# A change to a kernel

A Trainium2 kernel in raw Bass. Each change is traced through the code before it is run; then its result is given, and at the end why.

## The inputs

From the reference program:

~~~python
D_MODEL = 1024
BATCH = 1
SEQ = 512
DEPTH = 2
HEAD_DIM = 64
D_MIX = D_MODEL
N_HEADS_FOX = D_MIX // (2 * HEAD_DIM)
N_HEADS_DIL = D_MIX // (2 * HEAD_DIM)
D_FOX = N_HEADS_FOX * HEAD_DIM
D_DIL = N_HEADS_DIL * HEAD_DIM
N_IN = 4 * D_FOX + N_HEADS_FOX + 4 * D_DIL
PLE_DIM = 256
ROPE_THETA = 500000.0
ROPE_DIM = HEAD_DIM // 4
DILATED_PATTERNS = ((128, 1), (512, 4), (2048, 16))
BLOCK = 128
EPS = 1e-6
NEG = -1e30
FORGET_BIAS_INIT = 3.0
CHUNK = 64
N_MEM = 256
D_MIX_2 = D_MODEL
D_A = D_MIX_2 // 2
D_B = D_MIX_2 - D_A
HGRN_KDIM = 128
HGRN_HEADS = D_A // HGRN_KDIM
HGRN_VDIM = D_A // HGRN_HEADS
POOL_WINDOWS = (2, 4, 8, 16)
POOL_GROUPS = len(POOL_WINDOWS)
POOL_CH = D_B // POOL_GROUPS
D_IN = 4 * D_A + D_B
D_FF = ((8 * D_MODEL // 3) + 127) // 128 * 128
XA_HEADS = 4
XA_HEAD_DIM = D_MODEL // XA_HEADS
_drawn_inputs = setup_inputs
def setup_inputs(seed=0):
    out = dict(first_inputs(seed))
    for name, value in second_inputs(seed + 1).items():
        if name != "x":
            out[name + "_2"] = value
    return out
def setup_inputs(seed=0):
    import zlib
    import numpy as np
    out = dict(_drawn_inputs(seed))
    spreads = {}
    factors = {'b_f': 40.952,
     'qk_norm_g': 3.672,
     'ple_norm_g': 3.472,
     'xa_norm_2': 5.451,
     'mem_norm_2': 3.752}
    for name, (base, spread) in spreads.items():
        noise = np.random.default_rng([zlib.crc32(name.encode()), seed]).standard_normal(out[name].shape)
        drawn = base * np.exp(spread * noise) if base else spread * noise
        out[name] = __import__('jax').numpy.asarray(drawn.astype(out[name].dtype))
    for name, factor in factors.items():
        out[name] = (out[name] * factor).astype(out[name].dtype)
    return out
~~~

## The kernel

This version passes the check below. Parts that the changes do not touch are left out, as marked.

~~~python
from contextlib import ExitStack
import numpy as np
import concourse.bass as bass
from concourse import mybir
F32 = mybir.dt.float32
F32R = mybir.dt.float32r
I32 = mybir.dt.int32
U8 = mybir.dt.uint8
ALU = mybir.AluOpType
ACT = mybir.ActivationFunctionType
AX = mybir.AxisListType
P = 128
DEPTH = 2
SEQ = 512
NT = SEQ // P
D = 1024
KD = D // P
EPS = 1e-6
# ... lines 19 to 27 left out
MT = NMEM // P
DFF = 2816
DA = 512
HH = 4
# ... lines 32 to 34 left out
BLK = 2048
# ... lines 36 to 40 left out
SOFF = (S0, S1, S2, S3)
PTOFF = (0, 512, 1024, 896)
SUMS_BANK = 7
def constants():
# ... lines 45 to 55 left out
    ident = np.eye(P, dtype=np.float32)
# ... lines 57 to 70 left out
    after = (s > t).astype(np.float32)
# ... lines 72 to 84 left out
        self.sem, self.base = sem, base
    def at(self, n):
        return self.sem, self.base + n
# ... lines 88 to 114 left out
    def scalar(self, act):
        pass
    def vector(self, dve):
        pass
# ... lines 119 to 122 left out
def refine(dve, mean, root, scratch):
    dve.scalar_tensor_tensor(scratch, root, -0.5, root, ALU.mult, ALU.mult)
    dve.drain()
    dve.tensor_tensor(scratch, scratch, mean, ALU.mult)
    dve.drain()
    return dve.scalar_tensor_tensor(root, scratch, 1.5, root, ALU.add, ALU.mult)
class Weights:
    def __init__(self, sig, raw, hi, lo, dram):
        self.raw, self.hi, self.lo, self.dram = raw, hi, lo, dram
        self.loaded = [sig(f"w_loaded{i}", 0) for i in range(2)]
        self.hi_done, self.lo_done, self.used = sig("w_hi_done", 0), sig("w_lo_done", 0), sig("w_used", 0)
        self.next, self.hi_next, self.lo_next = 0, 0, 0
# ... lines 135 to 137 left out
    def load_piece(self, sp, j):
        part = slice(j * 512, (j + 1) * 512)
        sp.dma_start(self.raw[0][:, part], self.dram[0][:, part]).then_inc(self.piece_loaded[j].sem, 16)
        self.next = 1
    def piece_split_hi(self, act, j):
        part = slice(j * 512, (j + 1) * 512)
        act.wait_ge(*self.piece_loaded[j].at(16))
        act.activation(self.hi[0][:, part], self.raw[0][:, part], ACT.Copy)\
           .then_inc((self.piece_hi if j < 3 else self.hi_done).sem, 1)
        self.hi_next = 1
    def piece_split_lo(self, dve, j):
        part = slice(j * 512, (j + 1) * 512)
        dve.wait_ge(*(self.piece_hi.at(j + 1) if j < 3 else self.hi_done.at(1)))
        i = dve.tensor_tensor(self.lo[0][:, part], self.raw[0][:, part], self.hi[0][:, part], ALU.subtract)
        i.then_inc((self.piece_lo if j < 3 else self.lo_done).sem, 1)
        self.lo_next = 1
# ... lines 154 to 158 left out
    def load_upto(self, sp, end):
        for g in range(self.next, min(end, BLOCKS)):
            if g >= 2:
                sp.wait_ge(*self.lo_done.at(g - 1))
            sp.dma_start(self.raw[g % 2][:], self.dram[g]).then_inc(self.loaded[g % 2].sem, 16)
        self.next = max(self.next, min(end, BLOCKS))
    def split_hi(self, act, g):
        if g >= BLOCKS or g < self.hi_next:
            return
        assert g == self.hi_next, g
        self.hi_next += 1
        act.wait_ge(*self.loaded[g % 2].at(16 * (g // 2 + g % 2)))
        if g >= 2:
            act.wait_ge(*self.used.at(g - 1))
        act.activation(self.hi[g % 2][:], self.raw[g % 2][:], ACT.Copy).then_inc(self.hi_done.sem, 1)
    def split_lo(self, dve, g):
        if g >= BLOCKS or g < self.lo_next:
            return
        assert g == self.lo_next, g
# ... lines 178 to 183 stand in the diff
        eng.wait_ge(*self.used.at(g + 1))
    def part(self, g, a, n):
        return self.hi[g % 2][:, a:a + n], self.lo[g % 2][:, a:a + n]
def split_products(pe, out, still, moving, first, last):
    (sh, sl), (mh, ml) = still, moving
    pe.matmul(out, sh, mh, start=first, stop=False)
    pe.matmul(out, sh, ml, start=False, stop=False)
    return pe.matmul(out, sl, mh, start=False, stop=last)
def tokens_block(pe, w, g, u, half, outs, nt=NT, ready=None, before=None):
    w.ready(pe, g)
    order = [(j, t) for j in range(4) for t in range(nt)] if ready else [(j, t) for t in range(nt) for j in range(4)]
    for j, t in order:
# ... lines 196 to 201 left out
    last.then_inc(w.used.sem, 1)
def features_block(pe, w, g, u, outs, ready=None, chunk_done=None, hooks={}):
# ... lines 204 to 212 left out
    last.then_inc(w.used.sem, 1)
class Feed:
    def __init__(self, sig, k, u=None, gain=None, opening=False):
        self.k, self.u, self.gain = k, u, gain
        self.x = sig("x_done", 0 if opening else KD)
        self.hi, self.lo = (sig(n, KD if u else 0) for n in ("u_hi", "u_lo"))
        self.squared, self.summed = sig("x_squared", KD), sig("x_summed", KD - 1)
    def split_hi(self, act, c):
        act.wait_ge(*self.x.at(c + 1))
        act.activation(self.u[0][:, c, :], self.k.XT[:, c, :], ACT.Copy, scale=self.gain(c)).then_inc(self.hi.sem, 1)
# ... lines 223 to 232 left out
    def split_lo(self, dve, c):
        dve.wait_ge(*self.hi.at(c + 1))
        dve.scalar_tensor_tensor(self.u[1][:, c, :], self.k.XT[:, c, :], self.gain(c), self.u[0][:, c, :],
                                 ALU.mult, ALU.subtract).then_inc(self.lo.sem, 1)
# ... lines 237 to 243 left out
    def ready(self, pe, k):
        pe.wait_ge(*self.lo.at(k + 1))
class RowNorm:
    def __init__(self, sig, k, feed, bank=7, along=True, row_bank=None):
        self.k, self.feed, self.bank = k, feed, bank
        self.row_bank = bank if row_bank is None else row_bank
        self.summed, self.mean_ready, self.root_ready, self.ready = (
            sig(f"rows_{n}", 1) for n in ("summed", "mean", "root", "ready"))
        self.turned, self.row_ready = (sig(f"rows_{n}", 1 if along else 0) for n in ("turned", "row"))
# ... lines 253 to 258 left out
    def mean(self, dve):
# ... lines 260 to 263 left out
        dve.reciprocal(k.rt[:], k.sums[:]).then_inc(self.mean_ready.sem, 1)
    def root(self, act):
        act.wait_ge(*self.mean_ready.at(1))
        act.activation(self.k.rt[:], self.k.rt[:], ACT.Sqrt).then_inc(self.root_ready.sem, 1)
    def refine(self, dve):
        k = self.k
        dve.wait_ge(*self.root_ready.at(1))
        refine(dve, k.sums[:], k.rt[:], k.scratch[:])
        dve.drain()
        dve.tensor_scalar(k.nrt[:], k.rt[:], -1.0, None, ALU.mult).then_inc(self.ready.sem, 1)
    def turn(self, pe):
        k = self.k
        pe.wait_ge(*self.ready.at(1))
        for t in range(NT):
            i = pe.transpose(k.PS[:, self.row_bank, t * P:(t + 1) * P], k.rt[:, t:t + 1].to_broadcast([P, P]), k.ident)
        i.then_inc(self.turned.sem, 1)
# ... lines 280 to 282 left out
class Opening(Stage):
    def __init__(self, sig, k, m, feed, ins):
        self.k, self.m, self.feed, self.ins = k, m, feed, ins
# ... lines 286 to 301 left out
        sp.dma_start(k.ident[:], ins["ident"]).then_inc(self.ident_arrived.sem, 16)
# ... lines 303 to 309 left out
    def scalar(self, act):
        k, m, feed = self.k, self.m, self.feed
        for c in range(KD):
# ... lines 313 to 317 left out
            act.activation(feed.u[0][:, c, :], k.XT[:, c, :], ACT.Copy, scale=feed.gain(c)).then_inc(feed.hi.sem, 1)
# ... lines 319 to 326 left out
    def vector(self, dve):
        k, m, feed = self.k, self.m, self.feed
        dve.memset(k.ones[:], 1.0)
        for c in range(KD):
            if c < 4:
                k.w.piece_split_lo(dve, c)
            feed.split_lo(dve, c)
        k.w.split_lo(dve, 1)
        for c in range(KD):
            feed.total(dve, c)
        dve.wait_ge(*self.fa_hi.at(1))
        dve.tensor_tensor(m.fa_both[:, :, NH:2 * NH], m.fa_raw[:], m.fa_both[:, :, 0:NH], ALU.subtract).then_inc(self.fa_lo.sem, 1)
# ... lines 339 to 341 left out
    def scalar(self, act):
        m = self.m
        act.wait_ge(*self.angles.at(2))
        act.activation(m.cos[:], m.red[:], ACT.Sin)
        act.activation(m.sin[:], m.ang[:], ACT.Sin)
# ... lines 347 to 371 left out
class Residual(Stage):
    def __init__(self, sig, k, g0, u, feed, ready, aside=None, banks=(4, 5, 6, 7)):
        self.k, self.g0, self.u, self.feed, self.u_ready, self.aside, self.banks = k, g0, u, feed, ready, aside, banks
        self.first_done, self.turn, self.begun = sig("res_first", 3), None, 0
    def bank(self, c):
        return self.k.PS[:, self.banks[c] if c < 4 else c, :]
    def begin(self, pe, c):
        assert c == self.begun
        self.begun += 1
# ... lines 381 to 383 left out
        for f in range(2):
            i = split_products(pe, self.bank(f), self.k.w.part(self.g0, c * 256 + f * P, P), [x[:, c, :] for x in self.u],
# ... lines 386 to 415 stand in the diff
                self.feed.split_hi(act, c)
                self.feed.square(act, c)
# ... lines 418 to 424 stand in the diff
                if c % 2 == 0 and b:
                    dve.wait_ge(*self.first_done.at(b))
                else:
                    k.w.wait_used(dve, self.g0 + b)
                dve.tensor_tensor(k.XT[:, c, :], self.bank(c), k.XT[:, c, :], ALU.add).then_inc(feed.x.sem, 1)
                feed.split_lo(dve, c)
# ... lines 431 to 478 stand in the diff
    def __getitem__(self, at):
        return (self.first if at[1] < NT else self.rest)[at]
class HeadScores:
    def __init__(self, sig, k, m, mask):
        self.PS, self.m, self.mask = k.PS, m, mask
        self.scored, self.shifted, self.exped, self.turned = (
            sig(f"att_{n}", t) for n, t in (("scored", NH), ("shifted", NH), ("exped", NH * NT), ("turned", NH)))
        self.tops = sig("att_tops", NH)
        self.at = [k.PS[:, 1, 384:512], k.PS[:, 2, 0:256], k.PS[:, 1, 0:384], k.PS[:, 0, 0:512]]
# ... lines 488 to 494 left out
    def add_mask(self, dve, h):
        m = self.m
        dve.wait_ge(*self.scored.at(h + 1))
        if h >= 2:
            dve.wait_ge(*self.turned.at(h - 1))
# ... lines 500 to 508 left out
    def exps(self, act, h):
        m = self.m
        act.wait_ge(*self.shifted.at(h + 1))
        for t in range(NT):
            part = m.S[h % 2][:, SOFF[t]:SOFF[t] + (t + 1) * P]
            act.activation(part, part, ACT.Exp, bias=m.nmax[h % 2][:, t:t + 1],
                           accum_out=m.psum[h % 4][:, t:t + 1]).then_inc(self.exped.sem, 1)
# ... lines 516 to 525 left out
class PairScores:
    def __init__(self, sig, k, m, mask):
        self.PS, self.m, self.mask = k.PS, m, mask
        self.scored, self.shifted, self.exped, self.turned = (
            sig(f"att_{n}", t) for n, t in (("scored", NH), ("shifted", NH), ("exped", NH * NT), ("turned", NH)))
        self.tops = sig("att_tops", NH // 2)
    def at(self, odd, t):
        bank, a = ((2, 384), (0, 0), (2, 0), (0, 0))[t]
        return self.PS[:, bank + odd, a:a + (t + 1) * P]
# ... lines 535 to 555 left out
    def mask_tops(self, dve, pair):
        dve.wait_ge(*self.scored.at(2 * pair + 1))
        if pair >= 2:
            dve.wait_ge(*self.turned.at(2 * pair - 2))
# ... lines 560 to 570 left out
    def exps(self, act, h):
        m = self.m
        act.wait_ge(*self.shifted.at(h + 1))
        for t in range(NT):
            part = m.SP[h % 4][:, SOFF[t]:SOFF[t] + (t + 1) * P]
# ... lines 576 to 595 left out
class HeadsProjection(Stage):
    def __init__(self, sig, k, m, g0, u, layer, dilated, scores, opening, rows=None, u_ready=None, mixed=None, rows_free=None):
        self.k, self.m, self.g0, self.u, self.layer, self.dilated = k, m, g0, u, layer, dilated
        self.scores, self.opening, self.rows, self.u_ready, self.mixed, self.rows_free = scores, opening, rows, u_ready, mixed, rows_free
        self.z_out, self.sq_done, self.mean_ready = sig("heads_z_out", 2 * NT), sig("heads_sq_done", 2), sig("heads_mean_ready", 2)
        self.rstd_ready, self.normed, self.turned = sig("heads_rstd_ready", 2), sig("heads_normed", 2), sig("heads_turned", 2)
# ... lines 602 to 627 left out
    def heads(self, j, odd):
# ... lines 629 to 634 left out
    def scalar(self, act):
        k, m, w, g0 = self.k, self.m, self.k.w, self.g0
# ... lines 637 to 648 left out
        def root(j):
            act.wait_ge(*self.mean_ready.at(j + 1))
            act.activation(m.rstd[:], m.rstd[:], ACT.Sqrt).then_inc(self.rstd_ready.sem, 1)
        def even_heads(j):
            act.wait_ge(*self.turned.at(j + 1))
            dst, src = self.heads(j, 0)
# ... lines 655 to 707 left out
    def vector(self, dve):
        k, m, w, g0 = self.k, self.m, self.k.w, self.g0
# ... lines 710 to 717 left out
        def norm(j):
# ... lines 719 to 741 left out
        def odd_heads(j):
            dve.wait_ge(*self.turned.at(j + 1))
            dst, src = self.heads(j, 1)
# ... lines 745 to 791 left out
    def tensor(self, pe):
        k, m, w, g0, u = self.k, self.m, self.k.w, self.g0, self.u
        def turn(j):
            pe.wait_ge(*self.normed.at(j + 1))
            for pair in range(NH // 2):
                for t in range(NT):
                    a = t * NH * HEAD + pair * P
                    i = pe.transpose(k.PS[:, pair, t * P:(t + 1) * P], m.zn[j][:, a:a + P], k.ident)
            i.then_inc(self.turned.sem, 1)
        def project(part, half, bank, before=None):
# ... lines 802 to 875 left out
class Attention(Stage):
# ... lines 877 to 879 left out
        self.out_done, self.mixed = sig("att_out", PAIRS), sig("att_mixed", PAIRS)
        self.inverse, self.spread, self.weighed = sig("att_inverse", PAIRS), sig("att_spread", PAIRS), sig("att_weighed", PAIRS)
        self.widened = sig("att_widened", PAIRS)
        self.hi, self.lo = sig("mix_hi", PAIRS), sig("mix_lo", PAIRS)
    def copy_act(self, act, h):
# ... lines 885 to 887 left out
        banks = self.COPIED[h % 2]
        flat = self.k.PS[:, self.TURNED:self.TURNED + banks, :].rearrange("p a n -> p (a n)")
        act.activation(self.m.PT[h % self.BUFFERS][:, 0:512 * banks], flat, ACT.Copy).then_inc(self.pt_act.sem, 1)
    def copy_dve(self, dve, h):
# ... lines 892 to 894 left out
        banks = self.COPIED[h % 2]
# ... lines 896 to 898 left out
    def invert(self, dve, pair):
        dve.wait_ge(*self.scores.exped.at(NT * (2 * pair + 2)))
        for odd in range(2):
            i = dve.reciprocal(self.m.rinv[pair % 2][:, :, odd], self.m.psum[(2 * pair + odd) % 4][:])
        i.then_inc(self.inverse.sem, 1)
# ... lines 904 to 938 left out
    def hi_of(self, act, pair):
        act.wait_ge(*self.mixed.at(pair + 1))
        act.activation(self.dest[0][:, self.first + pair, :], self.m.o[pair % 2][:], ACT.Copy).then_inc(self.hi.sem, 1)
    def lo_of(self, dve, pair):
        dve.wait_ge(*self.hi.at(pair + 1))
        dve.tensor_tensor(self.dest[1][:, self.first + pair, :], self.m.o[pair % 2][:], self.dest[0][:, self.first + pair, :],
                          ALU.subtract).then_inc(self.lo.sem, 1)
    def turn(self, pe, h):
        pe.wait_ge(*self.scores.exped.at(NT * (h + 1)))
        if h >= 1:
            pe.wait_ge(*self.pt_act.at(h))
            pe.wait_ge(*self.pt_dve.at(h))
        flat = self.k.PS[:, self.TURNED:self.TURNED + 3, :].rearrange("p a n -> p (a n)")
        for j in range(NT):
            for t in range(j, NT):
                a = PTOFF[j] + (t - j) * P
                i = pe.transpose(flat[:, a:a + P], self.S(h)[:, SOFF[t] + j * P:SOFF[t] + (j + 1) * P], self.k.ident)
        i.then_inc(self.scores.turned.sem, 1)
class HeadsAttention(Attention):
    TURNED, SPREAD, BUFFERS, COPIED = 3, 6, 2, (1, 1)
    def S(self, h):
        return self.m.S[h % 2]
    def scalar(self, act):
        for pair in range(PAIRS):
            a, b = 2 * pair, 2 * pair + 1
            self.scores.exps(act, b)
            self.copy_act(act, a)
            if pair == 0:
                self.proj.silu(act, 3)
            else:
                self.hi_of(act, pair - 1)
            self.copy_act(act, b)
            if pair < PAIRS - 1:
                self.scores.exps(act, a + 2)
        self.hi_of(act, PAIRS - 1)
# ... lines 974 to 1017 left out
class PairAttention(Attention):
    TURNED, SPREAD, BUFFERS, COPIED = 4, 7, 3, (2, 1)
    def S(self, h):
        return self.m.SP[h % 4]
    def scalar(self, act):
        m = self.m
        for pair in range(PAIRS):
            a, b = 2 * pair, 2 * pair + 1
            self.copy_act(act, a)
            if pair == 0:
                self.proj.silu(act, 3)
                act.activation(m.fetched[:], self.k.ones[:], ACT.Exp)
            self.copy_act(act, b)
            if pair < PAIRS - 1:
                self.scores.exps(act, a + 2)
                self.scores.exps(act, b + 2)
            if pair:
                self.hi_of(act, pair - 1)
        self.hi_of(act, PAIRS - 1)
# ... lines 1037 to 1107 left out
        self.arrived, self.hi, self.lo = sig("p_arrived", 16), sig("p_hi", 1), sig("p_lo", 1)
# ... lines 1109 to 1112 left out
    def split_hi(self, act):
        act.wait_ge(*self.arrived.at(16))
        act.activation(self.m.p_hi[:], self.m.p_raw[:], ACT.Copy).then_inc(self.hi.sem, 1)
    def split_lo(self, dve):
        dve.wait_ge(*self.hi.at(1))
        dve.tensor_tensor(self.m.p_lo[:], self.m.p_raw[:], self.m.p_hi[:], ALU.subtract).then_inc(self.lo.sem, 1)
    def sync(self, sp):
        self.k.w.load_upto(sp, self.g + 3)
    def scalar(self, act):
        m = self.m
        self.k.w.split_hi(act, self.g + 1)
        for pair in range(4):
            if pair < 3:
                act.wait_ge(*self.pair_done.at(pair + 1))
            else:
                self.k.w.wait_used(act, self.g)
            b = 2 * (pair % 2)
            act.activation(m.ple[:, 2 * pair:2 * pair + 2, :], self.k.PS[:, b:b + 2, :], ACT.Copy).then_inc(self.copied.sem, 1)
    def vector(self, dve):
        self.k.w.split_lo(dve, self.g + 1)
# ... lines 1133 to 1146 left out
        self.k, self.m, self.g0, self.u, self.feed, self.u_ready, self.rows = k, m, g0, u, feed, u_ready, rows
        self.first_done, self.scaled, self.sig_done = sig("res_first", 4), sig("gate_scaled", KD), sig("gate_sig", KD)
    def sync(self, sp):
        self.k.w.load_upto(sp, self.g0 + 6)
    def scalar(self, act):
        k = self.k
        self.rows.root(act)
        for b in range(4):
            k.w.split_hi(act, self.g0 + b + 1)
            if b == 0:
                self.rows.row(act)
            for c in (2 * b, 2 * b + 1):
                if c == KD - 1:
                    k.w.split_hi(act, self.g0 + 5)
                act.wait_ge(*self.scaled.at(c + 1))
                act.activation(self.m.sig[c % 2][:], self.m.sig[c % 2][:], ACT.Sigmoid).then_inc(self.sig_done.sem, 1)
                self.feed.split_hi(act, c)
                self.feed.square(act, c)
    def vector(self, dve):
        k, m, feed = self.k, self.m, self.feed
# ... lines 1167 to 1200 left out
    def __init__(self, sig, k, m, g0, u, u_ready, rows, feed, aside=None):
        self.k, self.m, self.g0, self.u, self.u_ready, self.rows, self.feed, self.aside = k, m, g0, u, u_ready, rows, feed, aside
# ... lines 1203 to 1222 left out
        k, m, w, feed = self.k, self.m, self.k.w, self.feed
# ... lines 1224 to 1260 left out
        k, m, w, feed = self.k, self.m, self.k.w, self.feed
# ... lines 1262 to 1375 left out
        self.arrived, self.masks_arrived, self.ready = sig("tables2_arrived", 16), sig("masks_arrived", 16), sig("masks_ready", 1)
# ... lines 1377 to 1386 left out
        self.k, self.m, self.g0, self.u, self.layer, self.u_ready, self.rows, self.ins, self.tables = (
            k, m, g0, u, layer, u_ready, rows, ins, tables)
# ... lines 1389 to 1393 left out
        self.lf, self.pooled, self.pool_copied = sig("mixer_lf", 1), sig("mixer_pooled", 4), sig("mixer_pool_copied", 4)
# ... lines 1395 to 1407 left out
        k, m, w, g0 = self.k, self.m, self.k.w, self.g0
# ... lines 1409 to 1455 left out
        k, m, w, g0 = self.k, self.m, self.k.w, self.g0
# ... lines 1457 to 1466 left out
        for part in (l0, l1):
# ... lines 1468 to 1478 left out
        for part in (l0, l1):
# ... lines 1480 to 1482 left out
        for part in (e0, e1):
# ... lines 1484 to 1519 left out
        k, m, w, g0 = self.k, self.m, self.k.w, self.g0
        def project(part, half, bank, ready=None, before=None):
            tokens_block(pe, w, g0 + 2 * part + half, self.u, half, lambda t: k.PS[:, bank + t, :], ready=ready, before=before)
        project(0, 0, 0, ready=self.u_ready)
        project(0, 1, 0, before=lambda pe, t: self.rows.sums(pe) if t == 1 else None)
        self.rows.turn(pe)
        project(1, 0, 4, before=lambda pe, t: pe.wait_ge(*self.rows.row_ready.at(1)) if t == 3 else None)
# ... lines 1527 to 1546 left out
class PoolAndStates(Stage):
# ... lines 1548 to 1553 left out
    def scalar(self, act):
        k, m, uh = self.k, self.m, self.u[0]
        act.wait_ge(*self.tables.arrived.at(16))
        k.w.wait_used(act, self.proj.g0 + 9)
        act.activation(uh[:, 6, 0:P], m.after, ACT.Copy).then_inc(self.tables_hi.sem, 1)
        for h in range(HH):
            act.activation(m.Q[:, h, :], k.PS[:, 4 + h, :], ACT.Copy).then_inc(self.proj.qread.sem, 1)
        act.activation(uh[:, 4:6, :].rearrange("p a n -> p (a n)"), m.level, ACT.Copy).then_inc(self.tables_hi.sem, 1)
        for c in range(NT):
            act.wait_ge(*self.suffix.at(c + 1))
            act.activation(m.Kp[:, c, :], k.PS[:, 4 + c, :], ACT.Exp).then_inc(self.suffix_exp.sem, 1)
    def vector(self, dve):
# ... lines 1566 to 1568 left out
        dve.tensor_tensor(self.u[1][:, 0:NT, :], m.LF[:], m.LFhi[:, :, 0:DA], ALU.subtract).then_inc(self.lf_lo.sem, 1)
# ... lines 1570 to 1577 left out
        dve.wait_ge(*self.proj.qread.at(HH))
# ... lines 1579 to 1617 left out
    def take_decays(self, act):
        act.wait_ge(*self.dec.at(1))
        act.activation(self.m.dec[:], self.k.PS[:, 4, 0:HH * 2], ACT.Exp).then_inc(self.dec_exp.sem, 1)
    def states(self, pe):
# ... lines 1622 to 1624 left out
        for c in range(NT - 1):
            for h in range(HH):
                cols = slice(h * P, (h + 1) * P)
                i = pe.matmul(k.PS[:, 5 + c, cols], m.Kp[:, c, cols], m.V[:, c, cols], start=True, stop=True)
        i.then_inc(self.outer.sem, 1)
class Recurrence(Stage):
    UNITS = 5
    def __init__(self, sig, k, m, states, u, tables):
        self.k, self.m, self.states, self.u, self.tables = k, m, states, u, tables
        U = self.UNITS
        self.mixed, self.keysweighed, self.kturned = sig("rec_mixed", NT), sig("rec_keysweighed", HH * LEVELS), sig("rec_kturned", HH)
# ... lines 1636 to 1642 stand in the diff
        return ap.rearrange("p (b two m) -> p b two m", two=2, m=mm)[:, :, side, :]
    def gpsimd(self, pool):
        m, right = self.m, self.right
        pool.wait_ge(*self.states.mapped_read.at(4))
        for i in range(2):
            pool.memset(m.AT[i][:], 0.0).then_inc(self.zeroed.sem, 1)
        for h in range(HH):
            pool.wait_ge(*self.kcopied.at(h + 1))
            pool.wait_ge(*self.exped.at(NT * (h + 1)))
# ... lines 1652 to 1654 left out
    def scalar(self, act):
# ... lines 1656 to 1659 left out
        def exps(h, tiles):
            for c in tiles:
                act.wait_ge(*self.summed.at(NT * h + c + 1))
                b = 2 * (c % 2)
                act.activation(m.E[(h + 1) % 2][:, :, c * P:(c + 1) * P],
                               k.PS[:, b:b + 2, :].rearrange("p a (l t) -> p (a l) t", t=P), ACT.Exp).then_inc(self.exped.sem, 1)
        act.wait_ge(*self.states.mapped_read.at(4))
        keys(0)
        exps(0, range(NT))
        self.states.take_decays(act)
# ... lines 1670 to 1680 stand in the diff
            act.activation(m.mix[:, :, h * P:(h + 1) * P], k.PS[:, 7, :].rearrange("p (c v) -> p c v", v=P), ACT.Square)\
# ... lines 1682 to 1689 stand in the diff
            dve.wait_ge(*self.exped.at(NT * (h + 1)))
            E = m.E[(h + 1) % 2]
            for n in levels:
# ... lines 1693 to 1698 left out
        def keep(h):
# ... lines 1700 to 1702 left out
            for unit in range(self.UNITS):
                dve.wait_ge(*self.scored.at(self.UNITS * h + unit + 1))
                b = 5 + unit % 2
                for n in (2 * unit, 2 * unit + 1):
# ... lines 1707 to 1713 left out
                if unit == self.UNITS - 1:
                    dve.copy_predicated(AT[:].rearrange("p c t -> p (c t)"), m.masks[:, LEVELS * 256:], k.PS[:, b, :])
                dve.drain()
# ... lines 1717 to 1725 stand in the diff
            dve.drain()
            dve.tensor_tensor(m.mix[:, :, h * P:(h + 1) * P], k.PS[:, 7, :].rearrange("p (c v) -> p c v", v=P),
                              m.G[:, :, h * P:(h + 1) * P], ALU.mult)
            dve.drain()
            dve.sem_inc(self.outread.sem, 1)
        dve.wait_ge(*self.zeroed.at(2))
        weigh(0, range(LEVELS))
        self.states.take_states(dve)
# ... lines 1734 to 1753 stand in the diff
            if h == 0:
                pe.wait_ge(*self.states.suffix_exp.at(1))
            elif h == 1:
# ... lines 1757 to 1759 left out
            for c in range(NT):
                i = pe.transpose(k.PS[:, 4, c * P:(c + 1) * P], m.K[:, c, h * P:(h + 1) * P], k.ident)
            i.then_inc(self.kturned.sem, 1)
        def sums(h, c):
            if NT * h + c >= 2:
                pe.wait_ge(*self.exped.at(NT * h + c - 1))
            for half in range(2):
                bank = k.PS[:, 2 * (c % 2) + half, :]
# ... lines 1768 to 1770 left out
        def scores(h):
            W = m.E[(h + 1) % 2]
            for unit in range(self.UNITS):
                pe.wait_ge(*self.weighed.at(self.UNITS * h + unit + 1))
                if h == 0 and unit < 2:
                    pe.wait_ge(*self.states.state_read.at(unit + 1))
                pe.wait_ge(*self.keysweighed.at(LEVELS * h + min(2 * unit + 2, LEVELS)))
                if self.UNITS * h + unit >= 2:
                    pe.wait_ge(*self.kept.at(self.UNITS * h + unit - 1))
# ... lines 1780 to 1790 left out
                                      m.Q[:, h, c * P:(c + 1) * P], start=True, stop=True)
                i.then_inc(self.scored.sem, 1)
                if unit < 2 and 1 <= h < HH - 1:
# ... lines 1794 to 1799 stand in the diff
                pe.wait_ge(*self.outread.at(h))
            else:
                pe.wait_ge(*self.states.state_read.at(NT - 1))
            cols = slice(h * P, (h + 1) * P)
# ... lines 1804 to 1820 left out
        for h in range(HH):
            scores(h)
# ... lines 1823 to 1831 stand in the diff
        self.k, self.m, self.g0, self.u, self.u_ready, self.rows, self.first, self.gain, self.mem_in = (
            k, m, g0, u, u_ready, rows, first, gain, mem_in)
# ... lines 1834 to 1839 left out
    def sync(self, sp):
        w = self.k.w
        w.load_upto(sp, self.g0 + 3)
        sp.wait_ge(*w.used.at(self.g0))
        sp.dma_start(self.m.mem_raw[:], self.mem_in).then_inc(self.mem_arrived.sem, 16)
        w.load_upto(sp, self.g0 + 14)
    def scalar(self, act):
        k, m, w, g0 = self.k, self.m, self.k.w, self.g0
# ... lines 1848 to 1864 left out
        if self.first:
            act.wait_ge(*self.mem_mean.at(1))
            act.activation(k.mem_rt[:], k.mem_rt[:], ACT.Sqrt).then_inc(self.mem_root.sem, 1)
# ... lines 1868 to 1885 left out
    def vector(self, dve):
        k, m, w, g0 = self.k, self.m, self.k.w, self.g0
# ... lines 1888 to 1895 left out
        for c in range(KD):
            dve.wait_ge(*self.mem_hi.at(c + 1))
            dve.scalar_tensor_tensor(m.mem_lo[:, c, :], m.mem_raw[:, c, :], self.gain(c), m.mem_hi[:, c, :],
                                     ALU.mult, ALU.subtract).then_inc(self.mem_lo.sem, 1)
        w.split_lo(dve, g0 + 4)
        if self.first:
# ... lines 1902 to 1904 left out
            dve.reciprocal(k.mem_rt[:], m.mem_mean[:]).then_inc(self.mem_mean.sem, 1)
            dve.wait_ge(*self.mem_root.at(1))
            refine(dve, m.mem_mean[:], k.mem_rt[:], m.mem_scratch[:]).then_inc(self.mem_ready.sem, 1)
# ... lines 1908 to 1924 left out
        k, m, w, g0 = self.k, self.m, self.k.w, self.g0
# ... lines 1926 to 1955 left out
class CrossAttention(Stage):
    BANKS = (4, 4, 0, 2)
# ... lines 1958 to 1960 left out
        self.scored, self.max, self.exped = sig("att_scored", XH), sig("att_shifted", XH), sig("att_exped", NT * XH)
        self.p, self.turned, self.ptact = sig("cross_p", XH), sig("att_turned", XH), sig("att_ptact", XH)
        self.ptdve, self.out, self.hi = sig("att_ptdve", XH), sig("att_out", 2 * XH), sig("mix_hi", 2 * XH)
        self.lo = sig("mix_lo", 2 * XH)
# ... lines 1965 to 1971 left out
    def scalar(self, act):
        k, m = self.k, self.m
        for h in range(XH):
            act.wait_ge(*self.turned.at(h + 1))
            act.activation(m.PTm[h % 2][:, 0, :], k.PS[:, self.BANKS[h], :], ACT.Copy).then_inc(self.ptact.sem, 1)
            if h + 2 < XH:
                self.exps(act, h + 2)
            for f in range(2):
                act.wait_ge(*self.out.at(2 * h + f + 1))
                act.activation(self.u[0][:, 2 * h + f, :], k.PS[:, 6 + f, :], ACT.Copy).then_inc(self.hi.sem, 1)
# ... lines 1982 to 1995 left out
    def vector(self, dve):
        k, m = self.k, self.m
        for h in range(XH):
            dve.wait_ge(*self.turned.at(h + 1))
            dve.tensor_copy(m.PTm[h % 2][:, 1, :], k.PS[:, self.BANKS[h] + 1, :]).then_inc(self.ptdve.sem, 1)
            if 2 <= h + 1 < XH:
                self.divide(dve, h + 1)
            if h + 2 < XH:
                self.maxes(dve, h + 2)
            for f in range(2):
                dve.wait_ge(*self.hi.at(2 * h + f + 1))
                dve.tensor_tensor(self.u[1][:, 2 * h + f, :], k.PS[:, 6 + f, :], self.u[0][:, 2 * h + f, :], ALU.subtract)\
                   .then_inc(self.lo.sem, 1)
# ... lines 2009 to 2047 left out
    def ready(self, pe, c):
        pe.wait_ge(*self.lo.at(c + 1))
class Closing(Stage):
    def __init__(self, sig, k, rows, feed, out):
        self.k, self.rows, self.feed, self.out = k, rows, feed, out
# ... lines 2053 to 2058 left out
    def scalar(self, act):
        self.rows.root(act)
    def vector(self, dve):
        k = self.k
        self.rows.mean(dve)
        self.rows.refine(dve)
        dve.wait_ge(*self.rows.turned.at(1))
        for c in range(KD):
            dve.scalar_tensor_tensor(k.XT[:, c, :], k.XT[:, c, :], k.final_gain[:, c:c + 1], k.PS[:, self.rows.bank, :],
                                     ALU.mult, ALU.mult).then_inc(self.done.sem, 1)
    def tensor(self, pe):
        k, feed = self.k, self.feed
# ... lines 2071 to 2093 left out
    m.sums, m.rstd, m.scratch = (mem.put(n, [P, NT * NH]) for n in ("sums1", "rstd1", "scratch1"))
# ... lines 2095 to 2105 left out
    at = mem.top
# ... lines 2107 to 2135 left out
    m.sig = [mem.put(f"sig{i}", [P, SEQ]) for i in range(2)]
# ... lines 2137 to 2142 left out
    m.level, m.after = m.table[:, 0:(LEVELS + 1) * P], m.table[:, (LEVELS + 1) * P:]
    m.masks = mem.put("masks", [P, (LEVELS + 2) * 256], U8)
    m.osum, m.orstd, m.scratch = (mem.put(n, [P, HH * NT]) for n in ("osum", "orstd", "scratch2"))
# ... lines 2146 to 2150 left out
    m.mix = mem.put("mix2", [P, NT, D])
# ... lines 2152 to 2196 left out
def mix_lo_ready(fox, dil):
    return lambda pe, c: pe.wait_ge(*(fox.lo.at(c + 1) if c < NT else dil.lo.at(c - NT + 1)))
def two_models(nc, ins, out):
    mem, k = Memory(nc), Box()
    k.PS = nc.alloc_psum_tensor("PS", [P, 8, 512], F32)
    ident = mem.put("ident", [P, P])
    k.ident = ident[:, :]
    k.ones = mem.put("ones", [P, 1])
    k.rt, k.nrt, k.sums, k.scratch = (mem.put(n, [P, NT]) for n in ("rt", "nrt", "sums", "scratch"))
# ... lines 2206 to 2212 left out
    raw, hi, lo = ([mem.put(f"w_{n}{i}", [P, BLK], t) for i in range(2)] for n, t in (("raw", F32), ("hi", F32R), ("lo", F32R)))
# ... lines 2214 to 2223 left out
    m2 = second_memory(mem, k, big, ua, rows_at)
# ... lines 2225 to 2231 left out
    with ExitStack() as ctx:
# ... lines 2233 to 2239 left out
        for layer in range(DEPTH):
# ... lines 2241 to 2252 left out
            mixed = [TwoParts(a, b) for a, b in zip(m1.MT, k.UA)]
# ... lines 2254 to 2262 left out
            free_rows = (k.w.used, g0 + NB1)
        u = k.UA
        tables = SecondTables(sig, m2, ins)
        for layer in range(DEPTH):
            g0 = DEPTH * NB1 + layer * NB2
            rows, u_ready = RowNorm(sig, k, feed), feed.ready
            feed = Feed(sig, k, k.UA, gain2(layer, 1))
            stages.append(FeedForward(sig, k, m2, g0, u, u_ready, rows, feed, None if layer else tables))
            rows = RowNorm(sig, k, feed)
            proj = MixerProjection(sig, k, m2, g0 + 33, k.UA, layer, feed.ready, rows, ins, tables)
# ... lines 2273 to 2280 stand in the diff
            attend = CrossAttention(sig, k, m2, k.UA, cross)
            feed = Feed(sig, k, k.UB, gain2(layer, 4))
            attend.follower = Residual(sig, k, g0 + 59, k.UA, feed, attend.ready)
# ... lines 2284 to 2286 left out
            stages.append(FeedForward(sig, k, m2, g0 + 63, k.UB, u_ready, rows, feed))
            u = k.UB
        stages.append(Closing(sig, k, RowNorm(sig, k, feed, bank=1), feed, out))
# ... lines 2290 to 2319 left out
def columns(a):
    return a.reshape(-1, KD, P).transpose(2, 0, 1)
# ... lines 2322 to 2325 left out
def kernel(**inputs):
# ... lines 2327 to 2337 left out
    def ffn(n):
        up, gate, down = wide_blocks(a[n + "_w1_2"]), wide_blocks(a[n + "_w3_2"]), deep_blocks(a[n + "_w2_2"])
        order = [up[:, 0], gate[:, 0]]
# ... lines 2341 to 2375 left out
~~~

## The check

Each version is built for the chip and then run in the instruction-level simulator with its race detector on. The run must end, and the outputs must be finite and agree with the reference within bounds. A version can fail by a data race, a semaphore race, a deadlock, NaN or inf, wrong values, a read of memory that it has not written, or a refusal by the build. The simulator fills memory that was never written with NaN and refuses most reads of bytes that still belong to an earlier tile.

## Change 1, to the kernel above

~~~diff
--- before.py
+++ after.py
@@ -178,6 +178,15 @@
         self.lo_next += 1
         dve.wait_ge(*self.hi_done.at(g + 1))
         dve.tensor_tensor(self.lo[g % 2][:], self.raw[g % 2][:], self.hi[g % 2][:], ALU.subtract).then_inc(self.lo_done.sem, 1)
+    def lo_quarter(self, dve, g, j):
+        part = slice(j * 512, (j + 1) * 512)
+        if j == 0:
+            assert g == self.lo_next, g
+            self.lo_next += 1
+            dve.wait_ge(*self.hi_done.at(g + 1))
+        i = dve.tensor_tensor(self.lo[g % 2][:, part], self.raw[g % 2][:, part], self.hi[g % 2][:, part], ALU.subtract)
+        if j == 3:
+            i.then_inc(self.lo_done.sem, 1)
     def ready(self, pe, g):
         pe.wait_ge(*self.lo_done.at(g + 1))
     def wait_used(self, eng, g):
@@ -386,30 +395,25 @@
                                c == 0, c == KD - 1)
         if c == KD - 1:
             i.then_inc(self.k.w.used.sem, 1)
-    def halves_block(self, pe):
-        w, turn = self.k.w, self.turn
-        def tile(c):
-            for f in range(2):
-                i = split_products(pe, self.bank(f), w.part(self.g0, c * 256 + f * P, P), [x[:, c, :] for x in self.u],
-                                   c == NT, c == NT - 1)
-            return i
-        w.ready(pe, self.g0)
-        pe.wait_ge(*turn.rec.kept.at(turn.rec.UNITS * HH))
-        for c in range(NT, KD):
-            pe.wait_ge(*turn.lo.at(turn.place(c)))
-            tile(c)
-        turn.recurrent(pe)
-        for c in range(NT):
-            pe.wait_ge(*turn.lo.at(turn.place(c)))
-            i = tile(c)
-        i.then_inc(w.used.sem, 1)
+    def tile(self, pe, b, c):
+        order, w = self.turn.ORDER, self.k.w
+        if c == order[0]:
+            w.ready(pe, self.g0 + b)
+        pe.wait_ge(*self.turn.lo.at(self.turn.place(c)))
+        for f in range(2):
+            i = split_products(pe, self.bank(2 * b + f), w.part(self.g0 + b, c * 256 + f * P, P), [x[:, c, :] for x in self.u],
+                               c == order[0], c == order[-1])
+            if b and f == 0 and c == order[-1]:
+                i.then_inc(self.first_done.sem, 1)
+        if c == order[-1]:
+            i.then_inc(w.used.sem, 1)
     def sync(self, sp):
         if self.aside:
             self.aside.fetch(sp)
         self.k.w.load_upto(sp, self.g0 + 6)
     def scalar(self, act):
         for b in range(4):
-            self.k.w.split_hi(act, self.g0 + b + 1)
+            self.k.w.split_hi(act, self.g0 + b + (2 if self.turn and b < 2 else 1))
             if b == 1 and self.aside:
                 self.aside.split_hi(act)
             for c in (2 * b, 2 * b + 1):
@@ -418,7 +422,7 @@
     def vector(self, dve):
         k, feed = self.k, self.feed
         for b in range(4):
-            k.w.split_lo(dve, self.g0 + b + 1)
+            k.w.split_lo(dve, self.g0 + b + (2 if self.turn and b < 2 else 1))
             if b == 1 and self.aside:
                 self.aside.split_lo(dve)
             for c in (2 * b, 2 * b + 1):
@@ -431,48 +435,51 @@
                 feed.total(dve, c)
     def tensor(self, pe):
         if self.turn:
-            self.halves_block(pe)
-        started = self.turn or self.begun
+            self.turn.finish(pe, self)
         for c in range(self.begun, KD if self.begun else 0):
             self.begin(pe, c)
-        for b in range(1 if started else 0, 4):
+        for b in range(2 if self.turn else 1 if self.begun else 0, 4):
             if b >= 2:
                 pe.wait_ge(*self.feed.x.at(2 * (b - 2) + 2))
             features_block(pe, self.k.w, self.g0 + b, self.u, lambda f: self.bank(2 * b + f),
                            ready=self.u_ready if b == 0 else None, chunk_done=self.first_done if b else None)
-class TurnInTwo(Stage):
-    BANKS = (6, 0, 1, 2, 0, 1, 2, 3)
+class TurnByTiles(Stage):
+    ORDER = (4, 5, 6, 0, 1, 2, 7, 3)
+    BANKS = (1, 2, 0, 5, 0, 1, 2, 1)
     def __init__(self, sig, k, src, u, rec):
-        self.k, self.src, self.u, self.rec = k, src, u, rec
+        self.k, self.src, self.u, self.rec, self.out = k, src, u, rec, None
         self.turned, self.hi, self.lo = sig("mix_turned", KD), sig("mix_hi", KD), sig("mix_lo", KD)
     def place(self, c):
-        return (c + NT) % KD + 1
+        return self.ORDER.index(c) + 1
     def hi_of(self, act, c):
         act.wait_ge(*self.turned.at(self.place(c)))
         act.activation(self.u[0][:, c, :], self.k.PS[:, self.BANKS[c], :], ACT.Copy).then_inc(self.hi.sem, 1)
     def lo_of(self, dve, c):
         dve.wait_ge(*self.hi.at(self.place(c)))
         dve.tensor_tensor(self.u[1][:, c, :], self.k.PS[:, self.BANKS[c], :], self.u[0][:, c, :], ALU.subtract).then_inc(self.lo.sem, 1)
-    def turn(self, pe, t, c):
-        i = pe.transpose(self.k.PS[:, self.BANKS[c], t * P:(t + 1) * P], self.src[:, t, c * P:(c + 1) * P], self.k.ident)
-        if t == NT - 1:
-            i.then_inc(self.turned.sem, 1)
-    def pooled(self, pe):
-        for c in range(NT, KD):
-            for t in range(NT):
-                self.turn(pe, t, c)
-    def recurrent(self, pe):
-        pe.wait_ge(*self.lo.at(NT))
+    def tile(self, pe, c):
+        earlier = [x for x in self.ORDER[:self.place(c) - 1] if self.BANKS[x] == self.BANKS[c]]
+        if earlier:
+            pe.wait_ge(*self.lo.at(self.place(earlier[-1])))
+        if c < NT:
+            pe.wait_ge(*self.rec.mixed.at(c + 1))
         for t in range(NT):
-            pe.wait_ge(*self.rec.mixed.at(t + 1))
-            for c in range(NT):
-                self.turn(pe, t, c)
-    def scalar(self, act):
-        for c in range(NT):
-            self.hi_of(act, c)
-    def vector(self, dve):
-        for c in range(NT):
-            self.lo_of(dve, c)
+            i = pe.transpose(self.k.PS[:, self.BANKS[c], t * P:(t + 1) * P], self.src[:, t, c * P:(c + 1) * P], self.k.ident)
+        i.then_inc(self.turned.sem, 1)
+    def finish(self, pe, out):
+        for c in (0, 1, 2):
+            self.tile(pe, c)
+        self.tile(pe, 7)
+        pe.wait_ge(*self.rec.outread.at(HH))
+        for c in (4, 5, 6):
+            out.tile(pe, 1, c)
+        for c in (0, 1, 2, 7):
+            out.tile(pe, 0, c)
+        self.tile(pe, 3)
+        out.tile(pe, 1, 0)
+        out.tile(pe, 0, 3)
+        for c in (1, 2, 7, 3):
+            out.tile(pe, 1, c)
 class TwoParts:
     def __init__(self, first, rest):
         self.first, self.rest = first, rest
@@ -1636,7 +1643,7 @@
         self.kcopied, self.summed, self.exped = sig("rec_kcopied", HH), sig("rec_summed", NT * HH), sig("rec_exped", NT * HH)
         self.weighed, self.scored, self.kept = sig("rec_weighed", HH * U), sig("rec_scored", U * HH), sig("rec_kept", U * HH)
         self.out, self.outsq, self.outread = sig("rec_out", HH), sig("rec_outsq", HH), sig("rec_outread", HH)
-        self.zeroed, self.mean, self.rstd = sig("rec_zeroed", 2), sig("rec_mean", 1), sig("rec_rstd", 1)
+        self.zeroed, self.mean, self.rstd = sig("rec_zeroed", 2), sig("rec_mean", 2), sig("rec_rstd", 2)
     @staticmethod
     def right(ap, n, side=1):
         mm = P >> (n + 1)
@@ -1670,11 +1677,13 @@
         keys(1)
         exps(1, range(NT))
         for h in range(HH):
-            if h == HH - 1:
-                for c in range(NT, KD):
-                    self.turn.hi_of(act, c)
+            if h == 0:
+                k.w.split_hi(act, self.turn.out.g0 + 1)
             if h + 2 < HH:
                 keys(h + 2)
+            if h == 2:
+                for c in (4, 5, 6):
+                    self.turn.hi_of(act, c)
             act.wait_ge(*self.out.at(h + 1))
             if h + 2 < HH:
                 exps(h + 2, (0, 1))
@@ -1682,8 +1691,31 @@
                .then_inc(self.outsq.sem, 1)
             if h + 2 < HH:
                 exps(h + 2, (2, 3))
-        act.wait_ge(*self.mean.at(1))
-        act.activation(m.orstd[:], m.orstd[:], ACT.Sqrt).then_inc(self.rstd.sem, 1)
+            if h == 2:
+                self.root(act, 0)
+        for c in (0, 1, 2, 7):
+            self.turn.hi_of(act, c)
+        self.root(act, 1)
+    def columns(self, n):
+        return slice(0, 3 * NT) if n == 0 else slice(3 * NT, HH * NT)
+    def root(self, act, n):
+        a = self.m.orstd[:, self.columns(n)]
+        act.wait_ge(*self.mean.at(n + 1))
+        act.activation(a, a, ACT.Sqrt).then_inc(self.rstd.sem, 1)
+    def invert(self, dve, n):
+        m, a = self.m, self.columns(n)
+        dve.tensor_scalar(m.osum[:, a], m.osum[:, a], 1.0 / P, EPS, ALU.mult, ALU.add)
+        dve.drain()
+        dve.reciprocal(m.orstd[:, a], m.osum[:, a]).then_inc(self.mean.sem, 1)
+    def norm(self, dve, n, heads):
+        m, a = self.m, self.columns(n)
+        dve.wait_ge(*self.rstd.at(n + 1))
+        refine(dve, m.osum[:, a], m.orstd[:, a], m.scratch[:, a])
+        dve.drain()
+        for h in heads:
+            part = m.mix[:, :, h * P:(h + 1) * P]
+            rs = m.orstd[:, h * NT:(h + 1) * NT].unsqueeze(2).to_broadcast([P, NT, P])
+            dve.tensor_tensor(part, part, rs, ALU.mult).then_inc(self.mixed.sem, 1)
     def vector(self, dve):
         k, m, right = self.k, self.m, self.right
         def weigh(h, levels):
@@ -1717,9 +1749,13 @@
                 dve.sem_inc(self.kept.sem, 1)
                 if h and unit == 0:
                     finish(h - 1)
+                    if h == HH - 1:
+                        self.invert(dve, 0)
                     weigh(h, (4, 5))
                 if h and unit == 1:
                     weigh(h, (6,))
+                if h == HH - 1 and unit == 3:
+                    self.turn.lo_of(dve, 6)
         def finish(h):
             dve.wait_ge(*self.outsq.at(h + 1))
             dve.tensor_reduce(m.osum[:, h * NT:(h + 1) * NT], m.mix[:, :, h * P:(h + 1) * P], AX.X, ALU.add)
@@ -1734,20 +1770,20 @@
         for h in range(HH):
             if h:
                 weigh(h, range(4))
+            if h in (1, 2):
+                for j in (2 * h - 2, 2 * h - 1):
+                    k.w.lo_quarter(dve, self.turn.out.g0 + 1, j)
+            if h == 3:
+                self.turn.lo_of(dve, 4)
+                self.turn.lo_of(dve, 5)
             keep(h)
-        for c in range(NT, KD):
+        self.norm(dve, 0, (0, 1, 2))
+        finish(HH - 1)
+        self.invert(dve, 1)
+        for c in (0, 1, 2, 7):
             self.turn.lo_of(dve, c)
-        finish(HH - 1)
-        dve.tensor_scalar(m.osum[:], m.osum[:], 1.0 / P, EPS, ALU.mult, ALU.add)
-        dve.drain()
-        dve.reciprocal(m.orstd[:], m.osum[:]).then_inc(self.mean.sem, 1)
-        dve.wait_ge(*self.rstd.at(1))
-        refine(dve, m.osum[:], m.orstd[:], m.scratch[:])
-        dve.drain()
-        for c in range(NT):
-            part = m.mix[:, c, 0:DA].rearrange("p (h v) -> p h v", v=P)
-            rs = m.orstd[:].rearrange("p (h c) -> p h c", c=NT)[:, :, c:c + 1]
-            dve.tensor_tensor(part, part, rs.to_broadcast([P, HH, P]), ALU.mult).then_inc(self.mixed.sem, 1)
+        self.norm(dve, 1, (3,))
+        self.turn.lo_of(dve, 3)
     def tensor(self, pe):
         k, m, right, (uh, ul) = self.k, self.m, self.right, self.u
         def turn_keys(h):
@@ -1794,6 +1830,12 @@
                     sums(h + 1, 2 + unit)
                 if unit == 3 and h < HH - 2:
                     sums(h + 2, 0)
+                if unit == 3 and h == 2:
+                    pe.wait_ge(*self.exped.at(NT * 3 + 3))
+                    self.turn.tile(pe, 4)
+                    self.turn.tile(pe, 5)
+                if unit in (1, 3) and h == 3:
+                    self.turn.out.tile(pe, 0, 4 if unit == 1 else 5)
         def outputs(h):
             pe.wait_ge(*self.kept.at(self.UNITS * (h + 1)))
             if h:
@@ -1823,9 +1865,11 @@
             if h + 2 < HH:
                 turn_keys(h + 2)
                 sums(h + 2, 1)
-            if h == HH - 1:
+            if h == 2:
                 pe.wait_ge(*self.exped.at(NT * HH))
-                self.turn.pooled(pe)
+                self.turn.tile(pe, 6)
+            if h == 3:
+                self.turn.out.tile(pe, 0, 6)
             outputs(h)
 class CrossProjection(Stage):
     def __init__(self, sig, k, m, g0, u, u_ready, rows, first, gain, mem_in):
@@ -2273,8 +2317,9 @@
             states = PoolAndStates(sig, k, m2, proj, k.UA, tables)
             rec = Recurrence(sig, k, m2, states, k.UA, tables)
             feed = Feed(sig, k, k.UB, gain2(layer, 2))
-            out2 = Residual(sig, k, g0 + 43, k.UA, feed, None)
-            rec.turn = out2.turn = TurnInTwo(sig, k, m2.mix, k.UA, rec)
+            out2 = Residual(sig, k, g0 + 43, k.UA, feed, None, banks=(4, 3, 6, 7))
+            rec.turn = out2.turn = TurnByTiles(sig, k, m2.mix, k.UA, rec)
+            rec.turn.out = out2
             stages += [proj, states, rec, out2.turn, out2]
             rows = RowNorm(sig, k, feed, along=False)
             cross = CrossProjection(sig, k, m2, g0 + 47, k.UB, feed.ready, rows, layer == 0, gain2(layer, 3), ins["mem"])
~~~

### Trace

1. The diff, in order.
- `Weights.lo_quarter`: new. Four 512-column subtractions into `lo[g % 2]`, one `lo_done` at j == 3.
- `Residual`: `halves_block` is removed. `tile(pe, b, c)` is added, using `turn.lo`, `first_done` and `used`. `split_hi`/`split_lo` use offset 2 for b < 2, and `tensor` starts features at b = 2.
- `TurnInTwo` becomes `TurnByTiles`: new ORDER, BANKS and `place`. `tile` and `finish` are added. Methods `scalar`, `vector`, `pooled` and `recurrent` are removed.
- `Recurrence`: `mean` and `rstd` totals become 2. Scalar gets `split_hi`, `hi_of` for (4,5,6) and (0,1,2,7), and `root` twice. Vector gets `invert`, `norm`, `lo_quarter` and `lo_of` calls. Tensor gets `turn.tile` and `out.tile` calls.
- Wiring: `banks=(4, 3, 6, 7)` and `rec.turn.out = out2`.

2. Places. ORDER (4,5,6,0,1,2,7,3) gives place 4→1, 5→2, 6→3, 0→4, 1→5, 2→6, 7→7, 3→8. Banks by c: 0→1, 1→2, 2→0, 3→5, 4→0, 5→1, 6→2, 7→1. `turned`, `hi` and `lo` are each declared with total KD = 8.

3. `lo_quarter`. The old `Residual` split block out.g0+1 first, under the assert `g == self.lo_next`, so the counters stand there. Act splits hi at h = 0 behind `used.at(g - 1)`. DVE does j = 0,1 at h = 1 and j = 2,3 at h = 2, with `hi_done.at(g + 1)` waited at j == 0. The one increment sits on the last quarter, and `keep(1)`, which contains drains, lies between the pairs. The weight load still waits on `lo_done`. SP has no gate from the recurrence stage in the printed lines. No fault here.

4. Do tiles 4 and 5 overwrite live sums? At h = 2, `sums(3, 2)` filled banks 0,1 and `sums(3, 3)` filled banks 2,3. PE waits `exped.at(NT*3+3)` = 15, which is the exp of c = 2 for h = 3, so banks 0,1 have been read. Tile 6 in bank 2 follows `exped.at(16)`. Act issued those exps in its h = 1 pass, before the `hi_of` waits of h = 2, so there is no cycle.

5. u chunks. `uh[:, 4:6]` holds the level table, which the sums presumably read (those matmul lines are left out). `hi_of(4)` waits `turned.at(1)`, attached to a transpose issued after `sums(3, 3)`. The Trainium skill's TensorE page has matmuls start and complete in program order, so the table is dead by then.

6. `out.tile(pe, 0, 4)` at h = 3, unit 1 writes banks 4 and 3. Could bank 4 still hold keys? PE has already waited `keysweighed` for h = 3, and pool passed `kcopied.at(4)` before giving it. Bank 3 was read by exped 16. `lo.at(1)` and `lo.at(2)` come from DVE before `keep(3)`, and `lo.at(3)` comes at unit 3. Unit 4 of the scores needs kept 18 and no later kept, and `out.tile(pe, 0, 6)` comes after it. That order can progress.

7. `outputs(3)` waits kept 20, so banks 5 and 6 are free afterwards. Bank 7 is covered by `outread.at(HH)` before `out.tile(pe, 1, 4)`. Groups in banks 3, 4, 6 and 7 stay separate, each opened by `c == order[0]`.

8. Norm in two parts. `invert(dve, 0)` runs after `finish(2)` on columns 0:12. Act `root(act, 0)` ends its h = 2 pass, and `norm(0)` gives mixed 1, 2, 3. The second part uses columns 12:16. The slice `h * NT:(h + 1) * NT` matches the layout of `osum`. `mixed` totals 4, as declared.

9. Finish phase. PE tile 0 waits lo 2 and mixed 1, tile 1 waits lo 3, tile 2 waits lo 1, and tile 7 waits `lo.at(4)`. Act runs `hi_of` for 0, 1, 2, 7 and then `root(act, 1)`. DVE runs `finish(3)`, `invert(1)`, `lo_of` for 0, 1, 2, 7, and `norm(1)`. Each wait so far is met: turned, hi and lo all reach 7, rstd reaches 2 and mixed reaches 4.

10. The last chunk, c = 3. PE `self.tile(pe, 3)` waits mixed 4 and brings `turned` to 8. DVE's last recurrence line is `self.turn.lo_of(dve, 3)`, which executes `dve.wait_ge(*self.hi.at(self.place(c)))` = `hi.at(8)`. Which instruction makes the eighth hi increment? The `hi_of` calls on act are `for c in (4, 5, 6)` at h == 2 and `for c in (0, 1, 2, 7)` after the loop. That is 3 + 4 = 7 increments.

11. Could c = 3 be converted elsewhere? The old conversion of chunks 0..3 stood in `TurnInTwo.scalar`, which the diff removes. `TurnByTiles` is printed in full and defines no `scalar`, so the inherited `pass` applies. `Residual.scalar` goes straight to `split_hi` and then `self.feed.split_hi(act, c)` and `square`; its loop holds no `turn.hi_of`. `finish` issues PE work only. The left-out lines of `Recurrence.scalar` predate the change, and `hi_of` for 3 was not there because the removed stage did it. The eighth increment therefore has no issuer.

12. Consequence. DVE stops at `hi.at(8)`. PE issues `out.tile(pe, 1, 0)`, then stops in `out.tile(pe, 0, 3)` at `lo.at(8)`, so block out.g0 never raises `used`. Act enters `Residual.scalar`, and `split_hi(out.g0 + 2)` waits on `used` for that block, so it stops too. Later stages add to hi semaphores only from act, which is itself stopped. Nothing can release the ring.

13. Remaining places. In `Residual`, b = 0 asks for g0+2 and b = 1 for g0+3. b = 2 repeats g0+3 and returns by `g < self.hi_next`, and b = 3 asks for g0+4. `first_done` gets 1 from `tile` and 2 from features, total 3. Bank 5 for output 5 would be free after lo 8. All of this would be consistent if it were reached.

14. Weighing. The bank reuse, accumulation groups and split norm all close on printed waits, and no race was found ahead of the stall. The missing eighth `hi` increment is independent of schedule and occurs in the first layer of the second model. The forecast is a hang: DVE waits on act's hi, PE on DVE's lo, and act on PE's used.

Verdict before the run: it deadlocks (chance of passing: 3 in 100).

### Result

The version deadlocked.

~~~text
DeadlockException: Deadlock detected!
simulate(): machine quiescent with 57 timeline(s) still parked — deadlock:
  core 0 I-13137: parked on SemWait { wait: SyncWait { sync_type: semaphore, id: 173, ant_name: Some("mix_lo"), wait_mode: sem_ge_imm, wait_value: Some(24), wait_reg: None }, receive_overhead_ns: 29 }
  core 0 I-13156:
~~~

## Trying a fix

Steps 10 to 12 name the fault: chunk 3 has no `hi_of`. The message's `mix_lo` wait of 24 fits `lo.at(8)` over a likely base of 16; its second entry is cut. Act must supply the eighth `hi`, after `root(act, 1)`, since `norm(1)` gates `turned` 8.

~~~diff
--- before.py
+++ after.py
@@ -1697,4 +1697,5 @@
             self.turn.hi_of(act, c)
         self.root(act, 1)
+        self.turn.hi_of(act, 3)
     def columns(self, n):
         return slice(0, 3 * NT) if n == 0 else slice(3 * NT, HH * NT)
~~~

Act now makes eight `hi` increments in ORDER. `root(act, 1)` releases `norm(1)`, mixed 4 releases tile 3, and `turned` 8 releases the new copy, so no ring forms. Bank 5 is free after kept 20, and `lo.at(8)` guards its reuse. The risk is a second fault hidden behind the stall: a race in a left-out line, a weight block in `Residual`, or the second layer. The printed waits close there, so a pass is likely. Chance of passing: 87 in 100.

The patched version passed the check.

The pass confirms that the eighth `hi` increment was what was missing, and that no second fault stood behind the stall in the simulator; the patched version was not run on a chip. The patch cures the fault: it adds the absent copy of chunk 3 and gives up no part of the change. A `scalar` in `TurnByTiles` with the same call would serve as well, since that stage stands between `rec` and `out2`.

## Why change 1 failed

The rule comes from the code: a wait needs increments that add up to the value it asks for. Before the change, `Recurrence.scalar` made four `hi` increments in its loop over `range(NT, KD)` and `TurnInTwo.scalar` made four in its loop over `range(NT)`, which matched the total of 8. The Trainium skill's page on debugging hangs lists unsatisfiable semaphore waits as a cause of hangs, so a chip would hang too (not run).

The trace in hindsight. The forecast was right. Step 10 decided it by counting the `hi` increments, step 11 found where the missing one had stood, and step 12 followed the stall to the PE wait. Step 5 rested on left-out lines for the readers of the level table, and step 11 argued about left-out lines of `Recurrence.scalar` without seeing them. The result supports step 11, since one added `hi_of` made the patched version pass. That pass also covers, in the simulator only, the bank reuse and split norm of steps 4 to 9 and the residual counts of step 13.

To carry over. When a stage's per-engine methods are removed and their loops spread over other stages, list every index that each loop covered and add up the increments on each semaphore against its largest wait. Check also that a restored producer stands after the work that it depends on.
